# A change to a kernel

A Trainium2 kernel in raw Bass. Each change is traced through the code before it is run; then its result is given, and at the end why.

## The inputs

From the reference program:

~~~python
D_MODEL = 1024
BATCH = 1
SEQ = 256
DEPTH = 1
MIX_WIDTH = D_MODEL
POOL_WIDTH = MIX_WIDTH // 2
POOL_WINDOWS = (2, 4, 8, 16)
N_POOL_GROUPS = len(POOL_WINDOWS)
POOL_GROUP_DIM = POOL_WIDTH // N_POOL_GROUPS
ATTN_WIDTH = MIX_WIDTH - POOL_WIDTH
HEAD_DIM = 64
N_ATTN_HEADS = ATTN_WIDTH // HEAD_DIM
DILATED_BRANCHES = ((128, 1), (512, 4), (2048, 16))
ATTN_BLOCK = 128
IN_WIDTH = POOL_WIDTH + 3 * ATTN_WIDTH
N_REL_BUCKETS = 32
REL_MAX_EXACT = N_REL_BUCKETS // 2
REL_MAX_DISTANCE = 2048
N_EXPERTS = 32
TOP_K = 4
D_EXPERT = D_MODEL
SWIGLU_LIMIT = 7.0
SWIGLU_ALPHA = 1.702
MOE_BLOCK = 128
PLE_DIM = 256
NORM_EPS = 1e-6
NEG_INF = -1e30
DEPTH_2 = 2
N_A_LAYERS = DEPTH_2 // 2
N_B_LAYERS = DEPTH_2 - N_A_LAYERS
LRU_WIDTH = D_MODEL
LRU_HEADS = 8
LRU_BLOCK = LRU_WIDTH // LRU_HEADS
CONV_WIDTH = 4
LRU_C = 8.0
ATTN_HEADS = 16
ATTN_HEAD_DIM = 64
ATTN_WIDTH_2 = ATTN_HEADS * ATTN_HEAD_DIM
Q_BLOCK = 128
PEER_HEADS = 8
PEER_NKEYS = 128
PEER_TOPK = 16
PEER_QDIM = 256
def setup_inputs(seed=0):
    out = dict(first_inputs(seed))
    for name, value in second_inputs(seed + 1).items():
        if name != "x":
            out[name + "_2"] = value
    return out
def setup_inputs(seed=0):
    import zlib
    import numpy as np
    out = dict(_drawn_inputs(seed))
    spreads = {}
    factors = {'b_gate_up': 8.0,
     'b_down': 8.0,
     'g_ple': 6.614,
     'norm_mix_2': 5.139,
     'a_b_r_2': 8.0,
     'a_b_i_2': 8.0,
     'kv_norm_2': 14.609,
     'norm_ffn_2': 35.966,
     'norm_ple_2': 64.0,
     'final_norm_2': 8.045}
    for name, (base, spread) in spreads.items():
        noise = np.random.default_rng([zlib.crc32(name.encode()), seed]).standard_normal(out[name].shape)
        drawn = base * np.exp(spread * noise) if base else spread * noise
        out[name] = __import__('jax').numpy.asarray(drawn.astype(out[name].dtype))
    for name, factor in factors.items():
        out[name] = (out[name] * factor).astype(out[name].dtype)
    return out
~~~

## The kernel

This version passes the check below. Parts that the changes do not touch are left out, as marked.

~~~python
from contextlib import ExitStack
import numpy as np
import concourse.bass as bass
import concourse.mybir as mybir
F32 = mybir.dt.float32
F32R = mybir.dt.float32r
BF16 = mybir.dt.bfloat16
I32 = mybir.dt.int32
U32 = mybir.dt.uint32
ACT = mybir.ActivationFunctionType
ALU = mybir.AluOpType
AX_X = mybir.AxisListType.X
P = 128
T = 256
D = 1024
DT = D // P
TT = T // P
W = DT * T
# ... lines 19 to 28 left out
CAP = 64
# ... lines 30 to 37 left out
PH, PTOP, PKEYS = 8, 16, 128
ROWS, MORE_ROWS, MORE_AT = 10, 1, 170
ROW = 2 * D
UNITS = TT * PH
PICKS = UNITS * PTOP
# ... lines 43 to 45 left out
PHASE = PH * PTOP
# ... lines 47 to 58 left out
ASK, ASK_COPY, SCORE, SCORE_KEEP = (45, 49), (49, 53), (49, 53), (50, 54)
TOKENS, CHOOSE = 54, 51
TAIL_TICKS = 9
# ... lines 62 to 74 stand in the diff
PLE_EARLY = 5
C_IDENT, C_ONES, C_TRIU, C_NTRI, C_NONES, C_IOTA = (P * k for k in range(6))
C_INV = 6 * P
C_COLS = C_INV + 4 * PAD
PARAMS = {}
for _name, _n in (("g_mix", DT), ("g_ffn", DT), ("g_ple", DT), ("g_final", DT), ("pool_scale", 4),
                  ("norm_mix", 2 * DT), ("conv_w", CONV * DT), ("conv_b", DT), ("b_r", DT), ("b_i", DT),
                  ("lam", DT), ("kv_norm", DT), ("norm_ffn", 2 * DT), ("norm_ple", 2 * DT), ("final", DT)):
# ... lines 83 to 123 left out
def chosen(f, t):
    if f == 0:
        return [FIRST_CHOICES[t]] if t in FIRST_CHOICES else []
    now = [(PH * f + 2 + j // 4, j % 4) for j in range(24) if int(1.75 * j) == t]
# ... lines 128 to 133 stand in the diff
    def __init__(self, eng, sem):
        self.eng, self.sem, self.n, self.turns = eng, sem, 0, 0
    def mark(self, ins):
# ... lines 137 to 139 left out
    def wait(self, n=None):
        self.eng.wait_ge(self.sem, self.turns + (self.n if n is None else n))
    def link(self, ins):
        self.mark(ins)
        self.wait()
# ... lines 145 to 149 left out
def program(nc, io, out):
    first = plan()
    slot, slot_loads, freed_by = ring_plan(first)
    with ExitStack() as ctx:
# ... lines 154 to 159 left out
        xT = sb("xT", [P, W])
        hT = sb("hT", [P, W])
# ... lines 162 to 164 left out
        rs = sb("rs", [P, 2 * T])
        eps = sb("eps", [P, 2])
        small = sb("small", [P, 4064])
        pT = sb("pT", [P, 2 * T])
        spare = sb("spare", [P, 3 * D])
        ps = ctx.enter_context(nc.psum_tensor("ps", [P, 8, BANK], F32))
        toeplitz = nc.dram_tensor("toeplitz", (HEADS1, P, SPAN), F32, kind="Internal").ap()
        bias_rows = nc.dram_tensor("bias_rows", (HEADS1, SPAN), F32, kind="Internal").ap()
        ident, ones = con[:, C_IDENT:C_IDENT + P], con[:, C_ONES:C_ONES + P]
        triu, ntri = con[:, C_TRIU:C_TRIU + P], con[:, C_NTRI:C_NTRI + P]
        nones, iota = con[:, C_NONES:C_NONES + P], con[:, C_IOTA:C_IOTA + P]
        def col(name, k=0):
            a, n = PARAMS[name]
            return par[:, a + k:a + k + 1]
        def tile(buf, c, n=T):
            return buf[:, c * n:(c + 1) * n]
# ... lines 181 to 187 left out
        x_ready, h_ready = sem("x_ready"), sem("h_ready")
        sq_ready, ss_done, rms_ready = sem("sq_ready"), sem("ss_done"), sem("rms_ready")
        eps_ready, p_loaded = sem("eps_ready"), sem("p_loaded")
        dve_step, act_step = sem("dve_step"), sem("act_step")
# ... lines 192 to 204 left out
        S = {n: sem(n) for n in names}
# ... lines 206 to 248 left out
        both_gains, sum_gains = small[:, 120:128], small[:, 128:136]
        sum_weights = small[:, 1024:2048]
        sq_sums = small[:, 2048:2048 + T]
        w_ri = big[:, (ROWS - 1) * ROW:ROWS * ROW]
        CHAIN = ROWS * ROW
        at = lambda a, n: big[:, CHAIN + a:CHAIN + a + n]
        xk, hd, hd2 = hT, xT[:, 0:D], xT[:, D:2 * D]
        k2, v2, q2 = at(0, 2 * D), at(2 * D, 2 * D), hd
        scr, gatebuf = at(4 * D, D), at(5 * D, D)
        a_buf, sp_buf, w_buf, spm_buf = at(6 * D, D), at(7 * D, D), hd2, small[:, 3520:3520 + 4 * P]
# ... lines 259 to 261 left out
        g_arg, g_rest = (small[:, 3456 + SHARE * k:3456 + SHARE * (k + 1)] for k in range(2))
        ss, rt, rr = (small[:, 3400 + 16 * k:3416 + 16 * k] for k in range(3))
        PLE, LRU, FINAL, FFN = 0, 2, 4, 6
# ... lines 265 to 273 left out
        def ask_bank(z, tt):
            return ((4, 4), (4, 0))[z][tt]
        def score_bank(z, tt):
            return ((0, 4), (4, 0))[z][tt]
        def of_tile(buf, b, tt):
            return buf.rearrange("p (c t) -> p c t", c=DT)[:, 4 * b:4 * b + 4, tt * P:(tt + 1) * P]
        sv, si, sif = small[:, 0:32], small[:, 32:64].bitcast(U32), small[:, 64:96]
        cand, cand2, p_tmp = small[:, 96:352], small[:, 352:608], small[:, 608:736]
        ci, cc, ccf = small[:, 736:752].bitcast(U32), small[:, 752:768].bitcast(U32), small[:, 768:784]
# ... lines 283 to 288 stand in the diff
        diag_at = small[:, 2304:2304 + DIAGS * SIDE]
        fold = small[:, 2816:2816 + SIDE]
        def rows(n):
# ... lines 292 to 299 left out
        def merged(f):
            return MERGED_BEFORE + f + 1
# ... lines 302 to 321 left out
        def _(sync):
# ... lines 323 to 325 left out
            def load(n, src, cols=SLOT, rows=P):
                free(n)
                sync.dma_start(ring[0:rows, slot[n], 0:cols], src).then_inc(w_loaded[slot[n]], 16)
# ... lines 329 to 361 left out
            def x_part(k):
                sync.dma_start(tile(xT, k, 512), io["x"][:, k * 512:(k + 1) * 512]).then_inc(x_loaded[k], 16)
# ... lines 364 to 402 left out
            sync.wait_ge(x_ready, 8)
# ... lines 404 to 458 left out
        def _(pe):
# ... lines 460 to 490 left out
            for c in range(DT):
                pe.wait_ge(h_ready, c + 1)
# ... lines 493 to 577 left out
            last.then_inc(S["root_turned"], 1)
# ... lines 579 to 732 left out
            def one_tile(seg, src, tt, bank, cs=range(DT), ready=None, at=0, between=()):
                for c in cs:
# ... lines 735 to 743 left out
                    elif c == DT - 1:
                        last.then_inc(S["tile_done"], 1)
# ... lines 746 to 748 left out
            def tile_sums(j):
                tt = j % TT
                pe.wait_ge(S["sq_summed"], j - FINAL + 1)
                pe.matmul(ps[:, sums_bank[j], 0:P], ones, sq_sums[:, tt * P:(tt + 1) * P], start=True, stop=True)\
                    .then_inc(S["ss_tile"], 1)
# ... lines 754 to 765 left out
            def plain_sums(j):
                tt = j % TT
                pe.wait_ge(S["sq_tile"], 2 * j + 2)
                pe.wait_ge(x_ready, 8)
# ... lines 770 to 776 left out
            one_tile("ple0", hsrc, 0, 4, ready=h_ready, at=DT)
# ... lines 778 to 780 left out
            one_tile("ple0", hsrc, 1, 6, ready=h_ready, at=2 * DT, between=[(3, lru_sums)])
            one_tile("a_x", hsrc, 0, 4, ready=h_ready, at=3 * DT, between=[(3, lambda: weighted_sums(LRU + 1))])
            one_tile("a_x", hsrc, 1, 6, ready=h_ready, at=4 * DT,
                     between=[(2, lambda: tile_sums(FINAL)), (3, lambda: tile_sums(FINAL + 1))])
            pe.wait_ge(gates_loaded, 32)
            pe.wait_ge(S["conv_ready"], DT)
            pe.wait_ge(S["rt_tile"], FINAL + 2)
# ... lines 788 to 797 left out
            def out_tile(tt, cs):
                for c in cs:
                    pe.wait_ge(S["gated_ready"], tt * DT + c + 1)
                    pe.wait_ge(a_out_loaded[c // 6], (96, 32)[c // 6])
                    for e in range(DT):
                        last = pe.matmul(ps[:, 2 * tt + e // 4, (e % 4) * P:(e % 4 + 1) * P], a_out[c][:, e * P:(e + 1) * P],
                                         tile(mT, c)[:, tt * P:(tt + 1) * P], start=(c == 0 and e % 4 == 0),
                                         stop=(c == DT - 1), skip_group_check=True)
                    if tt:
                        last.then_inc(a_out_used, 1)
                    elif c == DT - 1:
# ... lines 809 to 817 stand in the diff
                blocks = lambda c: slice(c * P, (c + 1) * P)
                def ple_chunk(k):
                    if q < TT:
# ... lines 821 to 826 left out
                def stationary(seg, src, bank, cs):
                    for c in cs:
                        w = ple_chunk(2 + c) if seg == "ple_" else chunk(first[f"{seg}{q}"] + c)
                        for z in range(2):
                            last = pe.matmul(ps[:, bank + z, :], src[:, blocks(c)], w[:, z * BANK:(z + 1) * BANK],
                                             start=(c == 0), stop=(c == DT - 1), skip_group_check=True)
                        last.then_inc(ple_used if seg == "ple_" else w_used, 1)
                def key_value(z, src, bank, cs):
                    for c in cs:
# ... lines 836 to 841 left out
                        for half_ in range(2):
                            last = pe.matmul(ps[:, bank + half_, :], src[:, blocks(c)],
                                             w[:, half_ * BANK:(half_ + 1) * BANK],
                                             start=(c == 0), stop=(c == DT - 1), skip_group_check=True)
                        last.then_inc(w_used if k >= AHEAD[q] else S["early_used"], 1)
                def turned(src, bank):
                    for c in range(DT):
                        last = pe.transpose(ps[:, bank + c // 4, blocks(c % 4)], src[:, blocks(c)], ident)
# ... lines 850 to 915 left out
                for g in range(GROUPS):
                    bank, no = (A, B)[g % 2], GROUPS * q + g
                    if t == HEADS + GROUP * g:
# ... lines 919 to 922 left out
                        for i in range(4):
                            c, lo = 2 * g + i // 2, DH * (i % 2)
                            for j in range(n):
                                last = pe.matmul(ps[:, bank + i % 2, blocks(i // 2 * n + j)],
                                                 k2[lo:lo + DH, j * D + c * P:j * D + (c + 1) * P],
                                                 q2[lo:lo + DH, blocks(c)], start=(i < 2 and j == 0),
                                                 stop=True, skip_group_check=True)
                        last.then_inc(S["z_done"], 1)
                    if t == HEADS + GROUP * g + SUMS:
# ... lines 932 to 934 left out
                        for b in range(2):
                            z = ps[:, bank + b, 0:2 * n * P].rearrange("p (i j t) -> p i j t", i=2, j=n)
                            two_heads = slice(2 * b, 2 * b + 2)
                            last = pe.matmul(z[:, :, tt, :], ntri, spm[:, two_heads, :], start=False, stop=True,
                                             skip_group_check=True)
                            if tt:
                                pe.matmul(z[:, :, 0, :], ntri, sp_all[:, two_heads, 0, :], start=False, stop=True,
                                          skip_group_check=True)
                                last = pe.matmul(z[:, :, 0, :], nones, spm[:, two_heads, :], start=False, stop=True,
                                                 skip_group_check=True)
                        last.then_inc(S["rc_done"], 1)
                    if t == HEADS + GROUP * g + WEIGH:
                        pe.wait_ge(S["a_ready"], no + 1)
                        for i in range(4):
                            h, lo = 4 * g + i, DH * (i % 2)
                            for j in range(n):
                                last = pe.matmul(ps[lo:lo + DH, bank, blocks(i // 2)],
                                                 v2[:, j * D + h * DH:j * D + (h + 1) * DH], w_buf[:, blocks((i % 2 * 2 + i // 2) * n + j)],
                                                 start=(j == 0), stop=(j == n - 1), skip_group_check=True)
# ... lines 954 to 959 left out
                    turn(2, B)
                for z in range(2):
                    if two(ASK[z]):
# ... lines 963 to 969 stand in the diff
                            for e in range(DT):
                                last = pe.matmul(ps[:, A + e // 4, blocks(e % 4)], w[:, blocks(e)], hd[:, blocks(c)],
# ... lines 972 to 978 stand in the diff
                    turned(hd, A).then_inc(S["tok_ready"], 1)
            def score_keys(q, z):
                keys = chunk(first[f"keys{z}_{q}"])
                for hp in range(8):
                    last = pe.matmul(ps[:, pair_b(q) + hp // 4, (hp % 4) * P:(hp % 4 + 1) * P],
# ... lines 984 to 990 stand in the diff
                                     start=True, stop=True)
                last.then_inc(S["scored"], 1)
            def tokens(tt):
                for c in range(DT):
                    last = pe.transpose(ps[:, tok_bank(tt) + c // 4, (c % 4) * P:(c % 4 + 1) * P],
                                        tile(hT, c)[:, tt * P:(tt + 1) * P], ident)
                last.then_inc(S["tok_ready"], 1)
            def residual(tt):
                pe.wait_ge(S["idx_ready"], PH)
                if tt:
                    pe.wait_ge(S["x_kept"], 2)
                for c in range(DT):
                    last = pe.transpose(ps[:, 4 + c // 4, (c % 4) * P:(c % 4 + 1) * P],
                                        tile(xT, c)[:, tt * P:(tt + 1) * P], ident)
                last.then_inc(S["x_turned"], 1)
            def picks(f, t):
                for k in range(f * PHASE + t * SHARE, f * PHASE + (t + 1) * SHARE):
                    pe.wait_ge(S["diags_ready"], k + 1)
                    by_halves = f == LAST and t >= LAST_MERGE
                    for r, tokens_ in enumerate(sides_of_rows()):
                        for z, at in enumerate(sides_of_rows()):
                            bank = out_bank(f) + (z if by_halves else r)
                            last = pe.matmul(ps[tokens_ if by_halves else at, bank, :], diagonal(k)[tokens_, :],
                                             rows(k)[tokens_, D + z * BANK:D + (z + 1) * BANK],
                                             start=(k % PHASE == 0), stop=((k + 1) % PHASE == 0), skip_group_check=True)
                    last.then_inc(S["rows_used"], 1)
            def merge(f):
                low, high = sides_of_rows()
                pe.wait_ge(S["sums_kept"], 2 * f + 2)
                pe.matmul(ps[low, out_bank(f) + 1, :], ident[high, high], gatebuf[high, 0:BANK], start=True, stop=True,
                          skip_group_check=True)
                pe.matmul(ps[high, out_bank(f), :], ident[low, low], gatebuf[low, 0:BANK], start=True, stop=True,
                          skip_group_check=True).then_inc(S["tile_done"], 1)
            def first_queries(g, cs):
                for c in cs:
                    if g == 0:
# ... lines 1027 to 1056 stand in the diff
                    one_tile("wqa", hsrc, 1, ask_bank(0, 1), cs=[t - FIRST_NEXT])
                if t == FIRST_NEXT + DT + 1:
                    scores(0, 1)
                for tt, begin in ((0, ASK_HERE), (1, ASK_NEXT)):
                    if t == begin and tt == 0:
                        pe.wait_ge(S["scores_kept"], 2)
                    if t == begin and tt == 1:
                        pe.wait_ge(S["idx_ready"], PH // 2)
                    if begin <= t < begin + DT:
                        one_tile("wqb", hsrc, tt, ask_bank(1, tt), cs=[t - begin])
# ... lines 1067 to 1076 left out
            for f in range(1, PHASES):
                if f >= 2:
                    pe.wait_ge(S["scores_kept"], 4 + 4 * (f - 1))
                for t in range(TICKS):
                    if f == LAST and t == LAST_MERGE:
                        merge(f)
                        pe.wait_ge(S["tile_done"], merged(f))
# ... lines 1084 to 1088 left out
        def _(act):
            step = Tally(act, act_step)
            def squares(k):
                for j in range(4):
                    if k:
                        act.wait_ge(x_ready, 4 * (k - 1) + j + 1)
                    else:
                        act.wait_ge(x_loaded[j], 16)
                    act.activation(tile(mT, j, 512), tile(xT, j, 512), ACT.Square).then_inc(sq_ready, 1)
# ... lines 1098 to 1123 left out
            for g in range(4):
                act.activation(tile(mT, g), half(0, g), ACT.Copy, scale=col("pool_scale", g)).then_inc(S["mix_ready"], 1)
# ... lines 1126 to 1133 left out
            for j in range(4):
                act.wait_ge(x_ready, j + 1)
                act.activation(tile(mT, j, 512), tile(xT, j, 512), ACT.Square).then_inc(sq_ready, 1)
            act.wait_ge(ss_done, 2)
            act.activation(rs[:, 0:T], ps[:, 7, 0:T], ACT.Sqrt, scale=1.0 / D, bias=eps[:, 0:1]).then_inc(rms_ready, 1)
            act.wait_ge(S["col_ready"], 1)
            for tt in range(TT):
                act.wait_ge(S["htok_done"], tt + 1)
                for b in range(2):
                    act.activation(mT[:, tt * D + b * BANK:tt * D + (b + 1) * BANK], ps[:, 2 * tt + b, :], ACT.Copy,
                                   scale=r_col[:, tt:tt + 1]).then_inc(S["htok_ready"], 1)
            for tt in range(TT):
                act.wait_ge(S["neg_top"], tt + 1)
                act.activation(r_exp[:, tt * 4:tt * 4 + 4], r_max[:, tt * 8:tt * 8 + 4], ACT.Exp,
                               bias=r_nmax[:, tt:tt + 1], accum_out=r_sum[:, tt:tt + 1]).then_inc(S["gate_exp"], 1)
# ... lines 1149 to 1203 left out
            def tile_squares(buf, tt, at):
                for b in range(2):
                    act.wait_ge(x_ready, at + 2 * tt + b + 1)
                    act.activation(of_tile(buf, b, tt), of_tile(xT, b, tt), ACT.Square).then_inc(S["sq_tile"], 1)
            def tile_root(j):
                tt = j % TT
                bias = eps[:, 1:2] if LRU <= j < FINAL else eps[:, 0:1]
                act.wait_ge(S["ss_tile"], j + 1)
                act.activation(rs[:, tt * P:(tt + 1) * P], ps[:, sums_bank[j], 0:P], ACT.Sqrt, scale=1.0 / D, bias=bias)\
                    .then_inc(S["rt_tile"], 1)
            def tile_gates(tt):
                if tt:
                    used_through(act, "ple0", 8)
                else:
                    act.wait_ge(S["tile_done"], 1)
# ... lines 1219 to 1227 left out
            act.activation(sp[:, 8:16], sp[:, 0:8], ACT.Exp, scale=-1.0).then_inc(S["lam_exp"], 1)
# ... lines 1229 to 1234 left out
            for tt in range(TT):
                for k, name in enumerate(("b_r", "b_i")):
                    act.wait_ge(S["gates_done"], 2 * tt + k + 1)
                    for h in range(DT):
                        act.activation(tile(lru[2 + k], h)[:, tt * P:(tt + 1) * P], narrow(2 * k, h), ACT.Sigmoid,
                                       bias=col(name, h)).then_inc(S["ri_ready"], 1)
# ... lines 1241 to 1249 left out
            for tt in range(TT):
                if tt:
                    used_through(act, "a_y", 8)
                else:
                    act.wait_ge(S["tile_done"], 3)
                for b in range(2):
                    act.activation(of_tile(lru[1], b, tt), ps[:, 4 + 2 * tt + b, :].rearrange("p (c t) -> p c t", c=4),
                                   ACT.Gelu_apprx_tanh).then_inc(S["yg_ready"], 1)
            def chain(q, t):
# ... lines 1259 to 1270 left out
                def gain(i, bank, *gains):
                    act.wait_ge(S["h_turned"], turn_no(q, i) + 1)
                    for dst, name, at in gains:
                        for c in range(4):
                            act.activation(dst[:, c * P:(c + 1) * P], ps[:, bank, c * P:(c + 1) * P], ACT.Copy,
                                           scale=col(name, at + c)).then_inc(S["hd_act"], 1)
# ... lines 1277 to 1326 left out
                for g in reversed(range(GROUPS)):
                    bank, no, cols = (A, B)[g % 2], GROUPS * q + g, 4 * n * P
                    if t == HEADS + GROUP * g + SOFT:
# ... lines 1330 to 1334 left out
                        step.mark(act.activation(a, a, ACT.Exp, scale=-1.0))
                    if t == HEADS + GROUP * g + LOGS:
                        a = a_buf[:, 0:cols]
                        step.wait()
                        act.activation(a, a, ACT.Ln, bias=1.0).then_inc(S["ln_ready"], 1)
                    if t == HEADS + GROUP * g + EXPS:
                        act.wait_ge(S["arg_ready"], no + 1)
                        act.activation(w_buf[:, 0:cols], w_buf[:, 0:cols], ACT.Exp).then_inc(S["w_exp"], 1)
# ... lines 1343 to 1347 left out
                if t == GAIN3:
                    gain(2, B, (hd, "norm_ffn", DT))
                for z in range(2):
                    if t == ASK_COPY[z]:
                        used_through(act, f"ask{z}_{q}", 8)
                        for b in range(2):
                            act.copy(halves(pq2[:, z * D:(z + 1) * D], b), ps[:, A + b, :]).then_inc(S["pq_ready"], 1)
                    if t == SCORE_KEEP[z]:
                        used_through(act, f"keys{z}_{q}", 1)
                        act.wait_ge(S["idx_ready"], PH * (q + 2))
# ... lines 1358 to 1361 left out
                act.wait_ge(S["rows_used"], PHASE * f + (2 * LAST_MERGE if f == LAST else PHASE))
                act.copy(gatebuf[low, 0:BANK], ps[low, out_bank(f) + 1, :]).then_inc(S["sums_kept"], 1)
            def queries(z, tt):
# ... lines 1365 to 1391 stand in the diff
                act.wait_ge(S["dots_ready"], n + 1)
                at = slice(k % PICKS, k % PICKS + SHARE)
# ... lines 1394 to 1400 stand in the diff
                        act.wait_ge(S["rows_used"], k + 1 - DIAGS)
# ... lines 1402 to 1415 stand in the diff
                    if f == 0:
                        if t == FIRST_NEXT + DT:
                            queries(0, 1)
                        if t == FIRST_NEXT + DT + 2:
                            keep(0)
                        for tt, begin in ((0, ASK_HERE), (1, ASK_NEXT)):
                            if t == begin + DT:
                                queries(1, tt)
                        if t == ASK_NEXT + DT + 2:
# ... lines 1425 to 1438 left out
        def _(dve):
            step = Tally(dve, dve_step)
            link, mark = step.link, step.mark
            def norm(k, gains, dsts=(hT,), sem_=h_ready):
                dve.wait_ge(rms_ready, k + 1)
                link(dve.reciprocal(rs[:, T:2 * T], rs[:, 0:T]))
                for dst, (name, at) in zip(dsts, gains):
                    for c in range(DT):
                        dve.scalar_tensor_tensor(tile(dst, c), tile(xT, c), col(name, at + c), rs[:, T:2 * T],
                                                 op0=ALU.mult, op1=ALU.mult).then_inc(sem_, 1)
            def add_to_x(seg, chunks):
                used_through(dve, seg, chunks)
                for b in range(4):
                    dve.tensor_tensor(tile(xT, b, 512), ps[:, b, :], tile(xT, b, 512), ALU.add).then_inc(x_ready, 1)
# ... lines 1453 to 1455 left out
            for c in range(DT):
                dve.wait_ge(x_loaded[c // 2], 16)
                dve.tensor_scalar(tile(hT, c), tile(xT, c), col("g_mix", c), None, ALU.mult).then_inc(S["u_ready"], 1)
# ... lines 1459 to 1463 left out
            for c in range(DT):
                dve.tensor_tensor(tile(mT, c), tile(hT, c), rs[:, T:2 * T], ALU.mult).then_inc(h_ready, 1)
# ... lines 1466 to 1519 left out
            for c in range(DT):
                dve.wait_ge(x_ready, c // 2 + 1)
                dve.tensor_scalar(tile(hT, c), tile(xT, c), col("g_ffn", c), None, ALU.mult).then_inc(S["u_ready"], 1)
            dve.wait_ge(S["root_turned"], 1)
            dve.reciprocal(r_col, ps[:, 5, 0:T].rearrange("p (k t) -> p k t", k=TT)[:, :, 0]).then_inc(S["col_ready"], 1)
# ... lines 1525 to 1566 left out
            def expert_pass(level):
# ... lines 1568 to 1592 left out
                def hidden(e, to=m_h):
                    n = e + base
                    for b in range(2):
# ... lines 1596 to 1602 left out
                        bias = lambda k: moe_bias[:, bass.ds(e * 16 + k, 4)].unsqueeze(2).broadcast_to((P, 4, CAP))
# ... lines 1604 to 1606 left out
                        dve.tensor_tensor(u, bank[:, :, CAP:P], bias(8 + 4 * b), ALU.add).then_inc(S["taken"], 1)
# ... lines 1608 to 1653 left out
            for tt in range(TT):
                for b in range(2):
                    dve.tensor_tensor(of_tile(xT, b, tt), wide_tile(G_OUT, b, tt), of_tile(xT, b, tt), ALU.add)\
                        .then_inc(x_ready, 1)
            def sum_blocks(j):
                tt = j % TT
                dve.wait_ge(S["sq_tile"], 2 * (j if j < FINAL else j - 2) + 2)
                blocks = mT.rearrange("p (c t) -> p t c", c=DT)
                dve.tensor_reduce(sq_sums[:, tt * P:(tt + 1) * P], blocks[:, tt * P:(tt + 1) * P, :], AX_X, ALU.add)\
                    .then_inc(S["sq_summed"], 1)
            def tile_norm(j, gain, move_x=False):
                tt = j % TT
                here, at = slice(tt * P, (tt + 1) * P), slice(T + tt * P, T + (tt + 1) * P)
                dve.wait_ge(S["rt_tile"], j + 1)
                link(dve.reciprocal(rs[:, at], rs[:, here]))
                for c in range(DT):
                    dst = xT if move_x else hT
                    ins = dve.scalar_tensor_tensor(tile(dst, c)[:, here], tile(xT, c)[:, here], gain(c), rs[:, at],
                                                   op0=ALU.mult, op1=ALU.mult)
                    if not move_x:
                        ins.then_inc(h_ready, 1)
                    elif c % 4 == 3:
                        ins.then_inc(x_ready, 1)
            def gated_embed(tt):
                for b in range(2):
# ... lines 1679 to 1681 left out
                    dve.tensor_tensor(of_tile(xT, b, tt), m, of_tile(xT, b, tt), ALU.add).then_inc(x_ready, 1)
# ... lines 1683 to 1714 left out
            def conv(tt):
# ... lines 1716 to 1718 left out
                else:
                    dve.wait_ge(S["tile_done"], 2)
# ... lines 1721 to 1773 left out
            def add_recurrent(tt):
                if tt:
                    dve.wait_ge(a_out_used, DT)
                else:
                    dve.wait_ge(S["tile_done"], 4)
# ... lines 1779 to 1789 stand in the diff
                link(dve.match_replace(tmp, vals[:, 0:8], src, -3e38))
                link(dve.max(vals[:, 8:16], tmp))
                link(dve.max_index(idx[:, 8:16], vals[:, 8:16], tmp))
# ... lines 1793 to 1800 stand in the diff
                at = slice(half_ * PTOP, (half_ + 1) * PTOP)
                top16(sv[:, at], si[:, at], src, p_tmp)
            def best_pairs(n):
                u = n % UNITS
                vals = cv[:, u * PTOP:(u + 1) * PTOP]
                mark(dve.tensor_copy(sif, si))
                a = sv[:, 0:PTOP].unsqueeze(2).broadcast_to((P, PTOP, PTOP))
# ... lines 1808 to 1814 stand in the diff
                place = iota[:, 0:PTOP].unsqueeze(1).broadcast_to((P, PTOP, PTOP))
                for which in range(2):
                    if which == 0:
# ... lines 1818 to 1828 left out
            def choose(n, piece):
                if piece < 2:
                    best_keys(n, piece)
                elif piece == 2:
# ... lines 1833 to 1835 left out
            def share(f, t):
                n = f * TICKS + t
                u = f * PH + t // SHARES
# ... lines 1839 to 1841 left out
                for k in range(n * SHARE, (n + 1) * SHARE):
                    dve.wait_ge(rows_loaded[row_buffer(k)], 16 * ROW_COUNT[k])
                    r = rows(k)[:, 0:D]
                    ins = dve.scalar_tensor_tensor(r, r, 1.0, tok, op0=ALU.mult, op1=ALU.mult,
                                                   accum_out=dots[:, k % PICKS:k % PICKS + 1])
# ... lines 1847 to 1857 left out
                if t % SHARES == 0:
                    dve.wait_ge(S["cv_exp"], u + 1)
# ... lines 1860 to 1867 left out
                dve.wait_ge(S["gelu_ready"], n + 1)
# ... lines 1869 to 1876 left out
            def chain(q, t):
# ... lines 1878 to 1892 left out
                def scale(i):
                    dve.tensor_scalar(scr, x, rms(i), None, ALU.mult).then_inc(S["hs_ready"], 1)
                def gain(i, bank, *gains):
                    dve.wait_ge(S["h_turned"], turn_no(q, i) + 1)
                    for dst, name, at in gains:
                        for c in range(4, DT):
                            dve.tensor_scalar(dst[:, c * P:(c + 1) * P], ps[:, bank + 1, (c - 4) * P:(c - 3) * P],
                                              col(name, at + c), None, ALU.mult).then_inc(S["hd_dve"], 1)
                if t == ADD:
# ... lines 1902 to 1904 left out
                    dve.wait_ge(S["tile_done"], merged(q))
# ... lines 1906 to 1909 left out
                if t == GAIN:
                    gain(0, A, (hd, "norm_ple", q // TT * DT))
                    if q == LAST:
                        m = update(q, 0)
                        dve.wait_ge(S["rms_kept"], m + 1)
                        dve.reciprocal(rr[:, m:m + 1], rt[:, m:m + 1]).then_inc(S["hs_ready"], 1)
# ... lines 1916 to 1958 left out
                if t == SCALE3:
                    scale(2)
                if t == GAIN3:
                    gain(2, B, (hd, "norm_ffn", DT))
            def keep_sums(f):
                high = sides_of_rows()[1]
                dve.wait_ge(S["rows_used"], PHASE * f + (2 * LAST_MERGE if f == LAST else PHASE))
# ... lines 1966 to 1978 stand in the diff
                        chain(f - 1, t)
            for t in range(TAIL_TICKS):
                chain(3, t)
        @block.gpsimd
        def _(pool):
# ... lines 1984 to 1994 left out
            for n in range(2 * UNITS):
                pool.wait_ge(S["idx_ready"], n + 1)
                for k in range(n * PTOP, (n + 1) * PTOP):
                    if k >= MORE_AT + MORE_ROWS:
                        pool.wait_ge(S["rows_used"], k + 1 - ROWS - MORE_ROWS)
                    elif k >= MORE_AT:
                        pool.wait_ge(w_used, first["proj_0"])
# ... lines 2002 to 2008 stand in the diff
                    pool.indirect_dma_start(out=rows(k), out_offset=None, in_=io[f"uv{n // UNITS}"],
                                            in_offset=bass.IndirectOffsetOnAxis(ap=rows_at[:, at:at + 1], axis=0))\
                        .then_inc(rows_loaded[row_buffer(k)], 16)
def kernel(**inputs):
# ... lines 2013 to 2024 left out
    named = {
# ... lines 2026 to 2028 left out
        "kv_norm": a["kv_norm_2"], "norm_ffn": a["norm_ffn_2"], "norm_ple": a["norm_ple_2"],
# ... lines 2030 to 2068 left out
~~~

## The check

Each version is built for the chip and then run in the instruction-level simulator with its race detector on. The run must end, and the outputs must be finite and agree with the reference within bounds. A version can fail by a data race, a semaphore race, a deadlock, NaN or inf, wrong values, a read of memory that it has not written, or a refusal by the build. The simulator fills memory that was never written with NaN and refuses most reads of bytes that still belong to an earlier tile.

## Change 1, to the kernel above

~~~diff
--- before.py
+++ after.py
@@ -62,13 +62,14 @@
 TANH_UNITS = 3, 4
 GELU_CUBE, GELU_SLOPE = 0.044715, (2.0 / np.pi) ** 0.5
 LAST, LAST_PROJ = PHASES - 1, 40
-MERGED_BEFORE = 7
-FIRST_NEXT, ASK_HERE, ASK_NEXT = 0, 11, 19
+MERGED_BEFORE = 8
+FIRST_NEXT, ASK_HERE, ASK_NEXT = 2, 13, 21
 FIRST_CHOICES = {0: (1, 2), 1: (1, 3), 2: (2, 0), 4: (2, 1), 6: (2, 2), 8: (2, 3), 10: (3, 0), 12: (3, 1), 14: (3, 2),
-                 16: (3, 3), 21: (4, 0), 22: (4, 1), 23: (4, 2), 24: (4, 3), 26: (5, 0), 28: (5, 1), 30: (5, 2),
+                 16: (3, 3), 23: (4, 0), 24: (4, 1), 25: (4, 2), 26: (4, 3), 27: (5, 0), 28: (5, 1), 30: (5, 2),
                  32: (5, 3), 34: (6, 0), 36: (6, 1), 38: (6, 2), 40: (6, 3), 42: (7, 0), 44: (7, 1), 45: (7, 2), 47: (7, 3),
                  50: (8, 0), 51: (8, 1), 53: (8, 2), 54: (8, 3), 56: (9, 0), 58: (9, 1), 60: (9, 2), 62: (9, 3)}
-QUERY_GROUPS = (range(0, 4), range(4, 8))
+QUERY_GROUPS = (range(0, 2), range(2, 4), range(4, 8))
+FIRST_ASK_BANK, FIRST_SCORE_BANK = (4, 1, 5), (6, 0, 1)
 EARLY, RESIDENT = 13, 7
 AHEAD = (EARLY, RESIDENT)
 SCRATCH = 4096
@@ -128,6 +129,8 @@
     if f < PHASES - 1 and CHOOSE <= t < CHOOSE + 8:
         now.append((PH * (f + 1) + (t - CHOOSE) // 4, (t - CHOOSE) % 4))
     return now
+def group_of(hp):
+    return [hp in es for es in QUERY_GROUPS].index(True)
 def by_tanh(f, t):
     return 1 <= f <= TT and t // SHARES in TANH_UNITS
 class Tally:
@@ -283,6 +286,7 @@
         pick = small[:, 784:912].bitcast(BF16)
         i12, e_row = small[:, 912:944], small[:, 944:960]
         p_sum, p_rec, p_nmax = (small[:, 960 + k * UNITS:960 + (k + 1) * UNITS] for k in range(3))
+        r_tok, r_neg = small[:, 1008:1009], small[:, 1009:1010]
         cv = small[:, 1024:1024 + PICKS]
         rows_at = small[:, 1280:1280 + PICKS].bitcast(U32)
         dots, acts, coef = (small[:, 1536 + k * PICKS:1536 + (k + 1) * PICKS] for k in range(3))
@@ -809,9 +813,7 @@
                         last.then_inc(S["tile_done"], 1)
             out_tile(0, range(DT))
             pe.wait_ge(S["ri_ready"], 4 * DT)
-            out_tile(1, range(0, 3))
-            tile_sums(FFN)
-            out_tile(1, range(3, 4))
+            out_tile(1, range(0, 1))
             def chain(q, t):
                 tt, A, B = q % TT, pair_a(q), pair_b(q)
                 n = tt + 1
@@ -963,7 +965,7 @@
                         if t == ASK[0]:
                             gained(2, 4, 4)
                         if t == ASK[1]:
-                            pe.wait_ge(S["pq_ready"], 8 + 4 * q + 2)
+                            pe.wait_ge(S["pq_ready"], 9 + 4 * q + 2)
                             score_keys(q, 0)
                         for c in two(ASK[z]):
                             w = chunk(first[f"ask{z}_{q}"] + c)
@@ -972,7 +974,7 @@
                                                  start=(c == 0 and e % 4 == 0), stop=(c == DT - 1), skip_group_check=True)
                             last.then_inc(w_used, 1)
                 if t == SCORE[1]:
-                    pe.wait_ge(S["pq_ready"], 8 + 4 * q + 4)
+                    pe.wait_ge(S["pq_ready"], 9 + 4 * q + 4)
                     pe.wait_ge(S["scores_kept"], 4 + 4 * q + 2)
                     score_keys(q, 1)
                 if t == TOKENS:
@@ -984,7 +986,7 @@
                                      tile(pq2, 8 * z + hp, P), keys[:, hp * P:(hp + 1) * P], start=True, stop=True)
                 last.then_inc(w_used, 1)
             def scores(z, tt):
-                pe.wait_ge(S["pq_ready"], 4 * z + 2 * tt + 2)
+                pe.wait_ge(S["pq_ready"], 4 * z + 2 * tt + 3)
                 for hp in range(8):
                     last = pe.matmul(ps[:, score_bank(z, tt) + hp // 4, (hp % 4) * P:(hp % 4 + 1) * P],
                                      asked(z, tt)[:, hp * P:(hp + 1) * P], keys0[z][:, hp * P:(hp + 1) * P],
@@ -1027,30 +1029,40 @@
                         pe.wait_ge(h_ready, 5 * DT + c + 1)
                     w = chunk(first["wqa"] + c)
                     for e in QUERY_GROUPS[g]:
-                        last = pe.matmul(ps[:, ask_bank(0, 0) + e // 4, (e % 4) * P:(e % 4 + 1) * P],
+                        last = pe.matmul(ps[:, FIRST_ASK_BANK[g], (e % 4) * P:(e % 4 + 1) * P],
                                          w[:, e * P:(e + 1) * P], tile(hT, c)[:, 0:P],
-                                         start=(c == 0 and e % 4 == 0), stop=(c == DT - 1), skip_group_check=True)
+                                         start=(c == 0 and e == QUERY_GROUPS[g][0]), stop=(c == DT - 1), skip_group_check=True)
                 if cs[-1] == DT - 1:
                     last.then_inc(S["tile_done"], 1)
             def first_scores(g):
                 pe.wait_ge(S["pq_ready"], g + 1)
                 for hp in QUERY_GROUPS[g]:
-                    last = pe.matmul(ps[:, score_bank(0, 0) + hp // 4, (hp % 4) * P:(hp % 4 + 1) * P],
+                    last = pe.matmul(ps[:, FIRST_SCORE_BANK[g], (hp % 4) * P:(hp % 4 + 1) * P],
                                      asked(0, 0)[:, hp * P:(hp + 1) * P], keys0[0][:, hp * P:(hp + 1) * P],
                                      start=True, stop=True)
                 last.then_inc(S["scored"], 1)
+            def turn_root():
+                pe.wait_ge(S["rt_tile"], FFN + 1)
+                pe.transpose(ps[:, 7, P:2 * P], rs[:, 0:P], ident).then_inc(S["root_turned"], 1)
             first_queries(0, range(DT))
             pe.wait_ge(keys_loaded, 32)
-            first_queries(1, range(0, 2))
+            out_tile(1, range(1, 2))
             first_scores(0)
-            first_queries(1, range(2, DT))
-            out_tile(1, range(4, 5))
+            tile_sums(FFN)
+            first_queries(1, range(DT))
+            turn_root()
+            first_queries(2, range(0, 2))
             first_scores(1)
-            out_tile(1, range(5, DT))
+            first_queries(2, range(2, DT))
+            out_tile(1, range(2, 3))
+            first_scores(2)
+            out_tile(1, range(3, DT))
+            pe.wait_ge(S["cv_ready"], 1)
             tokens(0)
             pe.wait_ge(x_ready, 20)
-            tile_sums(FFN + 1)
             for t in range(TICKS):
+                if t == 1:
+                    tile_sums(FFN + 1)
                 if t == FIRST_NEXT:
                     pe.wait_ge(h_ready, 7 * DT)
                 if FIRST_NEXT <= t < FIRST_NEXT + DT:
@@ -1365,27 +1377,28 @@
                 if tt:
                     used_through(act, ("wqa", "wqb")[z], DT)
                 else:
-                    act.wait_ge(S["tile_done"], 7)
+                    act.wait_ge(S["tile_done"], 8)
                 if z:
-                    act.wait_ge(S["scored"], 3 + tt)
+                    act.wait_ge(S["scored"], 4 + tt)
                 for b in range(2):
                     act.copy(tile(asked(z, tt), b, BANK), ps[:, ask_bank(z, tt) + b, :]).then_inc(S["pq_ready"], 1)
-            def first_queries():
-                for g, es in enumerate(QUERY_GROUPS):
+            def first_queries(gs):
+                for g in gs:
+                    es = QUERY_GROUPS[g]
                     act.wait_ge(S["tile_done"], 5 + g)
                     at = slice(es[0] * P, (es[-1] + 1) * P)
-                    src = ps[:, ask_bank(0, 0) + es[0] // 4, es[0] % 4 * P:(es[-1] % 4 + 1) * P]
+                    src = ps[:, FIRST_ASK_BANK[g], es[0] % 4 * P:(es[-1] % 4 + 1) * P]
                     act.copy(asked(0, 0)[:, at], src).then_inc(S["pq_ready"], 1)
             def keep(z):
-                act.wait_ge(S["scored"], 3 + 2 * z)
+                act.wait_ge(S["scored"], 4 + 2 * z)
                 for b in range(2):
                     act.copy(tile(mT, 2 * z + b, BANK), ps[:, score_bank(z, 1) + b, :]).then_inc(S["scores_kept"], 1)
             def exps(n):
                 act.wait_ge(S["cv_ready"], n + 1)
                 u = n % UNITS
                 e = cv[:, u * PTOP:(u + 1) * PTOP]
-                act.activation(e, e, ACT.Exp, bias=p_nmax[:, u:u + 1], accum_out=p_sum[:, u:u + 1])\
-                    .then_inc(S["cv_exp"], 1)
+                act.activation(e, e, ACT.Exp, scale=r_tok if n < PH else 1.0, bias=p_nmax[:, u:u + 1],
+                               accum_out=p_sum[:, u:u + 1]).then_inc(S["cv_exp"], 1)
             def share(f, t):
                 n = f * TICKS + t
                 k = n * SHARE
@@ -1394,7 +1407,8 @@
                 if by_tanh(f, t):
                     act.activation(acts[:, at], g_arg, ACT.Tanh, scale=GELU_SLOPE).then_inc(S["gelu_ready"], 1)
                 else:
-                    act.activation(acts[:, at], dots[:, at], ACT.Gelu_apprx_tanh).then_inc(S["gelu_ready"], 1)
+                    act.activation(acts[:, at], dots[:, at], ACT.Gelu_apprx_tanh, scale=1.0 if f else r_tok)\
+                        .then_inc(S["gelu_ready"], 1)
                 act.wait_ge(S["coef_ready"], n + 1)
                 for k in range(n * SHARE, (n + 1) * SHARE):
                     if k >= DIAGS:
@@ -1402,14 +1416,16 @@
                     act.activation(diagonal(k), fold, ACT.Copy, scale=coef[:, k % PICKS:k % PICKS + 1])\
                         .then_inc(S["diags_ready"], 1)
             tile_squares(mT, 0, 16)
+            first_queries([0])
             tile_root(FFN)
-            first_queries()
+            first_queries([1, 2])
             exps(0)
             tile_squares(mT, 1, 16)
-            tile_root(FFN + 1)
             for f in range(PHASES):
                 for t in range(TICKS):
                     share(f, t)
+                    if f == 0 and t == 1:
+                        tile_root(FFN + 1)
                     for n, piece in chosen(f, t):
                         if piece == 3:
                             exps(n)
@@ -1779,11 +1795,16 @@
                 for b in range(2):
                     dve.tensor_tensor(of_tile(xT, b, tt), ps[:, 2 * tt + b, :].rearrange("p (c t) -> p c t", c=4),
                                       of_tile(xT, b, tt), ALU.add).then_inc(x_ready, 1)
-                sum_blocks(FFN + tt)
-            def ffn_norm(tt):
-                tile_norm(FFN + tt, lambda c: col("norm_ffn", c))
             add_recurrent(0)
-            ffn_norm(0)
+            for c in range(DT):
+                dve.wait_ge(x_ready, 16 + c // 4 + 1)
+                dve.tensor_scalar(tile(hT, c)[:, 0:P], tile(xT, c)[:, 0:P], col("norm_ffn", c), None, ALU.mult)\
+                    .then_inc(h_ready, 1)
+            sum_blocks(FFN)
+            def token_factor():
+                dve.wait_ge(S["root_turned"], 2)
+                link(dve.reciprocal(r_tok, ps[:, 7, P:P + 1]))
+                link(dve.tensor_scalar(r_neg, r_tok, -1.0, None, ALU.mult))
             def top16(vals, idx, src, tmp):
                 link(dve.max(vals[:, 0:8], src))
                 mark(dve.max_index(idx[:, 0:8], vals[:, 0:8], src))
@@ -1793,8 +1814,9 @@
             def best_keys(n, half_):
                 f, hp = n // PH, 2 * (n % PH) + half_
                 if f == 0:
-                    dve.wait_ge(S["scored"], 4 if hp >= DT else [hp in es for es in QUERY_GROUPS].index(True) + 1)
-                    src = ps[:, score_bank(hp // 8, 0) + hp % 8 // 4, (hp % 4) * P:(hp % 4 + 1) * P]
+                    dve.wait_ge(S["scored"], 5 if hp >= DT else group_of(hp) + 1)
+                    bank = score_bank(1, 0) + hp % 8 // 4 if hp >= DT else FIRST_SCORE_BANK[group_of(hp)]
+                    src = ps[:, bank, (hp % 4) * P:(hp % 4 + 1) * P]
                 else:
                     dve.wait_ge(S["scores_kept"], 4 * (f - 1) + 2 * (hp // 8) + 2)
                     src = mT[:, hp * P:(hp + 1) * P]
@@ -1808,7 +1830,8 @@
                 b = sv[:, PTOP:2 * PTOP].unsqueeze(1).broadcast_to((P, PTOP, PTOP))
                 link(dve.tensor_tensor(cand.rearrange("p (a b) -> p a b", a=PTOP), a, b, ALU.add))
                 top16(vals, ci, cand, cand2)
-                dve.tensor_scalar(p_nmax[:, u:u + 1], vals[:, 0:1], -1.0, None, ALU.mult).then_inc(S["cv_ready"], 1)
+                dve.tensor_scalar(p_nmax[:, u:u + 1], vals[:, 0:1], r_neg if n < PH else -1.0, None, ALU.mult)\
+                    .then_inc(S["cv_ready"], 1)
             def rows_of(n):
                 u = n % UNITS
                 pk = pick.rearrange("p (k i) -> p k i", i=PTOP)
@@ -1966,13 +1989,18 @@
                 dve.tensor_copy(gatebuf[high, 0:BANK], ps[high, out_bank(f), :]).then_inc(S["sums_kept"], 1)
             for piece in range(4):
                 choose(0, piece)
+                if piece == 1:
+                    token_factor()
             for piece in range(2):
                 choose(1, piece)
             add_recurrent(1)
-            ffn_norm(1)
             for f in range(PHASES):
                 for t in range(TICKS):
                     share(f, t)
+                    if f == 0 and t == 0:
+                        sum_blocks(FFN + 1)
+                    if f == 0 and t == 1:
+                        tile_norm(FFN + 1, lambda c: col("norm_ffn", c))
                     if f == LAST and t == LAST_MERGE:
                         keep_sums(f)
                     if f:
@@ -2002,7 +2030,7 @@
                     elif k >= ROWS:
                         pool.wait_ge(S["rows_used"], k + 1 - ROWS)
                     elif k == 5:
-                        pool.wait_ge(S["scored"], 2)
+                        pool.wait_ge(S["scored"], len(QUERY_GROUPS))
                     elif k == 6:
                         pool.wait_ge(a_out_used, DT)
                     at = k % PICKS
~~~

### Trace

1. The hunks in order.
 - Constants: `MERGED_BEFORE` 8, `FIRST_NEXT, ASK_HERE, ASK_NEXT = 2, 13, 21`, shifted choice ticks, three query groups, `FIRST_ASK_BANK = (4, 1, 5)`, `FIRST_SCORE_BANK = (6, 0, 1)`.
 - `group_of`; new columns `r_tok`, `r_neg` in `small[:, 1008:1010]`.
 - PE: `out_tile(1, ...)` split anew; `pq_ready` targets plus one; banks of the first queries and scores; `turn_root` into `ps[:, 7, P:2P]`; `cv_ready` wait before `tokens(0)`; `tile_sums(FFN + 1)` at tick 1.
 - ACT: `tile_done` 8, `scored` 4, split `first_queries`, scale `r_tok` in `exps` and the Gelu, `tile_root(FFN + 1)` at tick 1.
 - DVE: tile 0 of `hT` without the root, `token_factor`, `best_keys` banks, `p_nmax` by `r_neg`, tile 1 sums and norm in ticks 0 and 1.
 - Pool: k == 5 waits `scored` 3.

2. Arithmetic. Tile 0 of `hT` is now x·gain with no 1/rms. Queries, key scores and candidate sums of units 0..7 all carry a positive factor rt per token, so the top-16 order stays. `exps` computes exp(r·v + bias) with bias = v0·(−r), the old softmax. Dots carry rt as well; the Gelu uses `scale=1.0 if f else r_tok`, and the Trainium skill (ScalarE page) gives func(scale·in + bias). Does the tanh path miss the factor? `by_tanh` requires `1 <= f <= TT`, so phase 0 never takes it. Units n < PH are exactly phase 0, both key halves included (`wqb` tile 0 reads the same `hT`).

3. The factor. `tile_sums` uses `ones`, so every partition of `rs[:, 0:P]` holds the same row of roots; the transpose gives partition t the root of token t in every column, and `ps[:, 7, P:P + 1]` is the right [P,1]. `root_turned` is at 1 from the expert part; `turn_root` makes it 2, and DVE waits 2. Both small ops are linked. ACT reads `r_tok` after `cv_ready`, or after `dots_ready`, both later DVE increments. Space: 960 + 3·16 = 1008, and `cv` begins at 1024, so the two columns are clear of the printed neighbours.

4. DVE on x. `add_recurrent(0)` brings `x_ready` to 17 and 18; chunks 0..3 wait 17, chunks 4..7 wait 18, matching `of_tile` b = 0, 1. `h_ready` moves 40 → 48, and `first_queries(0)` waits 40 + c + 1. The old `hT` readers on PE precede `out_tile(0)`, whose `tile_done` 4 `add_recurrent(0)` awaited. `tile_norm(FFN + 1)` then gives 56 = `7 * DT`.

5. `tile_done`: 4 after `out_tile(0)`; groups give 5, 6, 7; `wqb` tile 0 gives 8. ACT waits 5 + g, then 8. Merges begin at `merged(0)` = 9. Equal.

6. `pq_ready`: three group copies, then two for each of (0,1), (1,0), (1,1): 3, 5, 7, 9. `4 * z + 2 * tt + 3` is 5, 7, 9. The chain base 9 follows. `scored`: 3, then 4, 5, 6. `keep` waits 4 and 6; `queries(1, tt)` waits 4 and 5; `best_keys` with hp ≥ 8 waits 5. All met.

7. PSUM, first queries. Group 0: bank 4, columns 0..255; group 1: bank 1, columns 256..511; group 2: bank 5. `start` falls on the first e of each group at c = 0 and clears the bank's bits, so the group's other e overwrite at c = 0 and add later. Is bank 1 still being read by `add_recurrent(0)`? `h_ready` 48 comes after both adds in the DVE queue, so no. Scores: group 1 to bank 0, free for the same reason. Group 2 goes to bank 1 after `pq_ready` 3, which follows the ACT copy of group 1 out of it. Group 0 goes to bank 6 after `pq_ready` 1, behind ACT's Gelu reads of banks 6 and 7 in its FIFO.

8. Bank 7. `turn_root` waits `rt_tile` 7, so ACT has finished with the sums whichever bank they use. DVE reads column P after `root_turned`. `tokens(0)` fills two banks at `tok_bank(0)`, whose definition is left out. If these are 6 and 7, does it overrun the group 0 scores or the root? PE waits `cv_ready` 1; that increment follows both `best_keys` of unit 0 (hp 0, 1, all of group 0) and `token_factor`. Closed. `sums_bank[FFN]` is left out too; bank 6 would clash with the scores there, bank 7 with columns 0:P is clean beside P:2P.

9. `tile_sums(FFN + 1)` at tick 1 comes after `picks(0, 0)` opened its accumulation. Its bank is in an unseen line. In banks 4 or 5 it is free: the ACT copies of groups 0 and 2 are done, and `one_tile("wqa", ..., 1, 4)` begins at tick 2 after `h_ready` 56, which follows the ACT read. In `out_bank(0)` it would wipe a partial sum. The printed lines do not show which, so this remains a risk.

10. `sq_sums` is `small[:, 2048:2304]`, the same bytes as `coef`. Does `sum_blocks(FFN + 1)` after `share(0, 0)` destroy coefficients? Tile 1 writes 2176..2303, which is `coef[128:256]`; phase 0 uses 0..127. PE reads it in tick 1, long before phase 1. Tile 0's half was read before `ss_tile` 7, ahead of `share(0, 0)`.

11. Deadlock over ticks 0 and 1. DVE `share(0, 0)` needs `cv_exp` 1 and `gelu_ready` 1. ACT supplies them after `tile_squares(mT, 1, 16)`, which needs `x_ready` 20 from `add_recurrent(1)`, before the loop. PE passes `cv_ready` 1 and `x_ready` 20, does `picks(0, 0)`, then waits `sq_summed` 2 (`sq_tile` 12 has come). ACT completes `share(0, 1)` and then waits `ss_tile` 8; DVE completes `share(0, 1)` and then waits `rt_tile` 8. Neither waits for something behind it. `token_factor` needs `turn_root`, which needs `rt_tile` 7, which ACT issues after group 0's copy; no cycle.

12. Middle ticks. `wqa` runs at 2..9, `queries(0, 1)` at 10, `scores(0, 1)` at 11, `keep(0)` at 12, `ASK_HERE` 13 waits `scores_kept` 2. `ASK_NEXT` 21 waits `idx_ready` 4; unit 3 ends at tick 16, so banks 0 and 1 are read. Tick 21 copies `queries(1, 0)`. Scores would follow at 22 by the old spacing (the line is left out), and unit 4 starts at 23. Unit 4's piece 3 at 26 precedes its use at 32. `keep(0)` writes `mT` after `scored` 4, behind the DVE norm and so behind `sum_blocks(FFN + 1)`.

13. Gathers. Only two out chunks are done when `idx_ready` 1 can rise, where four were before. Do rows 0..5 lie over `a_out`? The allocation is left out; k == 6 still waits `a_out_used` 8, and loads of 96 and 32 (six and two chunks, two per row) fit rows 6..9, the last being `w_ri`. k == 5 waits for all three groups. `out_tile(1)` still covers 0, 1, 2, 3..7 once each, in banks 2 and 3, untouched by the new groups.

14. Operands: `[P, 1]` fp32 scale and bias on ACT, a [P,1] scalar on DVE, and a single PSUM input to the reciprocal are all allowed by the engine pages.

15. The counts, the scaling and the queue order agree. The riskiest new accesses are the group 0 scores in bank 6 with the root in bank 7, closed by `pe.wait_ge(S["cv_ready"], 1)`, and the late `tile_sums(FFN + 1)`, whose bank is unseen. The forecast is a pass, with wrong values as the next possibility.

Verdict before the run: it passes the check (chance of passing: 77 in 100).

### Result

The version passed the check.

## Why change 1 passed

A near version failed with a data race:

~~~text
PsumBankConflict: PSUM bank conflict (core 0): PE WRITE(ps) and the earlier DVE READ(ps) both use PSUM bank 0, partitions 0-31, and nothing orders them: the earlier instruction is DVE instruction #1014 and engine PE is only synchronized with DVE instructions through #1006.
Prior Instruction I-12230 : DVE MatchReplace out=[dt.float32@small_set+608:[[4064, 128], [1, 128]]] in=[dt.float32@small_set+16:[[4064, 128], [1, 8]], dt.float32@ps_set+128:[[4096, 128], [1, 128]]] imm_value=-3e+38  update:S[dve_step]++1
[cut]
~~~

From that version to this one (the hunks that bear on the fault; 2 others are left out):

~~~diff
--- before.py
+++ after.py
@@ -70,4 +70,5 @@
                  50: (8, 0), 51: (8, 1), 53: (8, 2), 54: (8, 3), 56: (9, 0), 58: (9, 1), 60: (9, 2), 62: (9, 3)}
 QUERY_GROUPS = (range(0, 2), range(2, 4), range(4, 8))
+FIRST_ASK_BANK, FIRST_SCORE_BANK = (4, 1, 5), (6, 0, 1)
 EARLY, RESIDENT = 13, 7
 AHEAD = (EARLY, RESIDENT)
@@ -129,4 +130,6 @@
         now.append((PH * (f + 1) + (t - CHOOSE) // 4, (t - CHOOSE) % 4))
     return now
+def group_of(hp):
+    return [hp in es for es in QUERY_GROUPS].index(True)
 def by_tanh(f, t):
     return 1 <= f <= TT and t // SHARES in TANH_UNITS
@@ -1035,5 +1038,5 @@
                 pe.wait_ge(S["pq_ready"], g + 1)
                 for hp in QUERY_GROUPS[g]:
-                    last = pe.matmul(ps[:, score_bank(0, 0) + hp // 4, (hp % 4) * P:(hp % 4 + 1) * P],
+                    last = pe.matmul(ps[:, FIRST_SCORE_BANK[g], (hp % 4) * P:(hp % 4 + 1) * P],
                                      asked(0, 0)[:, hp * P:(hp + 1) * P], keys0[0][:, hp * P:(hp + 1) * P],
                                      start=True, stop=True)
@@ -1812,6 +1815,7 @@
                 f, hp = n // PH, 2 * (n % PH) + half_
                 if f == 0:
-                    dve.wait_ge(S["scored"], 5 if hp >= DT else [hp in es for es in QUERY_GROUPS].index(True) + 1)
-                    src = ps[:, score_bank(hp // 8, 0) + hp % 8 // 4, (hp % 4) * P:(hp % 4 + 1) * P]
+                    dve.wait_ge(S["scored"], 5 if hp >= DT else group_of(hp) + 1)
+                    bank = score_bank(1, 0) + hp % 8 // 4 if hp >= DT else FIRST_SCORE_BANK[group_of(hp)]
+                    src = ps[:, bank, (hp % 4) * P:(hp % 4 + 1) * P]
                 else:
                     dve.wait_ge(S["scores_kept"], 4 * (f - 1) + 2 * (hp // 8) + 2)
~~~

The place most likely to break is a PSUM bank that holds one group's scores, still being read by DVE, while PE scores the next group. In `first_scores(g)` PE waits only `S["pq_ready"]` at `g + 1`, an ACT increment, so nothing holds it behind `best_keys`.

The near version wrote to `score_bank(0, 0) + hp // 4`, which is bank 0 for both `range(0, 2)` and `range(2, 4)`. Its message shows MatchReplace reading `ps_set+128` into `small_set+608`: key half 1 of unit 0, bank 0. The PE side is not named; it is likely `first_scores(1)`. Sync through #1006 fits `tile_sums(FFN)` waiting on `sum_blocks(FFN)`: five DVE instructions for half 0, then max, max_index and match_replace, reach #1014.

`FIRST_SCORE_BANK = (6, 0, 1)` separates the groups, and `best_keys` reads the same table. The next PE use of bank 6, if `tokens(0)` takes it, waits `S["cv_ready"]` 1. Banks 0 and 1 wait for `S["idx_ready"]` at `PH // 2` = 4. The kernel before the change was safe because its two groups used banks 0 and 1.

The deciding rule is in the message and on the PSUM page: two engines on one bank and quadrant must be ordered, disjoint columns included. The query copies were ordered already by `pq_ready` 1 in `first_scores(0)`.

On a chip. No chip run of this version is shown, and a pass in the simulator leaves that open.

The trace in hindsight. The forecast was right. Steps 7, 8 and 12 decided it: separate score banks, `cv_ready` before `tokens(0)`, `idx_ready` 4 before banks 0 and 1 are reused. None of them states that PE may score group 1 while DVE still reads group 0.

Step 11 is false: PE "then waits `sq_summed` 2". `tile_sums` waits `j - FINAL + 1`, which is 7 − 4 + 1 = 4. The same step says that ACT supplies both `cv_exp` 1 and `gelu_ready` 1 after `tile_squares(mT, 1, 16)`. Only `gelu_ready` 1 comes after it, because `exps(0)`, which raises `cv_exp` to 1, stands before that call. Neither slip changes the finding that there is no deadlock.

The bank of `tile_sums(FFN + 1)` in step 9, `tok_bank(0)` in step 8, the rows over `a_out` in step 13 and the score spacing in step 12 rested on left-out lines. The pass settles them for the simulator.

To carry over. When a group of PSUM results is split so that a reader starts on the first part earlier, check that the next part's matmuls go to another bank or quadrant, or wait for that reader; different columns of one bank and quadrant do not separate them.
